# A change to a kernel

A Trainium2 kernel in raw Bass. Each change is traced through the code before it is run; then its result is given, and at the end why.

## The inputs

From the reference program:

~~~python
D_MODEL = 1024
BATCH = 1
SEQ = 256
DEPTH = 1
CHUNK = 64
EPS = 1e-6
A_HEADS = 16
A_HEAD_DIM = 64
A_WIDTH = A_HEADS * A_HEAD_DIM
LEFT_CHUNKS = 8
BAND = (LEFT_CHUNKS + 1) * CHUNK
REL_CLIP = 128
SSM_INNER = 2 * D_MODEL
SSM_HEAD_DIM = 64
SSM_HEADS = SSM_INNER // SSM_HEAD_DIM
SSM_GROUPS = 4
SSM_HPG = SSM_HEADS // SSM_GROUPS
SSM_STATE = 128
CONV_WIDTH = 4
CONV_CH = SSM_INNER + 2 * SSM_GROUPS * SSM_STATE
DT_MIN = 0.001
DT_MAX = 0.1
MEM_LEN = 256
X_HEADS = 4
X_HEAD_DIM = 256
X_WIDTH = X_HEADS * X_HEAD_DIM
N_BRANCH = 3
IN_SPLITS = (
    A_WIDTH,
    2 * A_WIDTH,
    3 * A_WIDTH,
    3 * A_WIDTH + SSM_INNER,
    3 * A_WIDTH + SSM_INNER + CONV_CH,
    3 * A_WIDTH + SSM_INNER + CONV_CH + SSM_HEADS,
    3 * A_WIDTH + SSM_INNER + CONV_CH + SSM_HEADS + X_WIDTH,
)
IN_COLS = 3 * A_WIDTH + SSM_INNER + CONV_CH + SSM_HEADS + X_WIDTH + N_BRANCH * D_MODEL
N_EXPERTS = 32
TOP_K = 4
D_EXPERT = D_MODEL
SWIGLU_LIMIT = 7.0
SWIGLU_ALPHA = 1.702
~~~

The reference program's inputs, by name, type and shape:

~~~text
x: float32 [1, 256, 1024]
mem: float32 [1, 256, 1024]
norm_mix: float32 [1, 1024]
w_in: float32 [1, 1024, 12320]
a_q_gain: float32 [1, 64]
a_k_gain: float32 [1, 64]
a_rel_bias: float32 [1, 16, 257]
conv_w: float32 [1, 4, 3072]
conv_b: float32 [1, 3072]
dt_bias: float32 [1, 32]
a_log: float32 [1, 32]
d_skip: float32 [1, 32]
ssm_norm: float32 [1, 2048]
norm_mem: float32 [1, 1024]
w_mem_kv: float32 [1, 1024, 2048]
x_q_gain: float32 [1, 256]
x_k_gain: float32 [1, 256]
w_br_a: float32 [1, 1024, 1024]
w_br_b: float32 [1, 2048, 1024]
w_br_c: float32 [1, 1024, 1024]
w_out: float32 [1, 1024, 1024]
norm_ffn: float32 [1, 1024]
w_router: float32 [1, 1024, 32]
b_router: float32 [1, 32]
w_gate: float32 [1, 32, 1024, 1024]
b_gate: float32 [1, 32, 1024]
w_up: float32 [1, 32, 1024, 1024]
b_up: float32 [1, 32, 1024]
w_down: float32 [1, 32, 1024, 1024]
b_down: float32 [1, 32, 1024]
~~~

## The kernel

This version passes the check below. Parts that the changes do not touch are left out, as marked.

~~~python
from contextlib import ExitStack
import concourse.bass as bass
from concourse import mybir
P = 128
F32 = mybir.dt.float32
F32R = mybir.dt.float32r
BF16 = mybir.dt.bfloat16
I32 = mybir.dt.int32
U32 = mybir.dt.uint32
ALU = mybir.AluOpType
ACT = mybir.ActivationFunctionType
AX = mybir.AxisListType.X
EPS = 1e-6
D = 1024
T = 256
TT = T // P
KC = D // P
NB = 512
A_HEADS, A_DIM = 16, 64
X_HEADS, X_DIM = 4, 256
MEM = 256
CHUNK = 64
REL_CLIP = 128
INNER = 2048
GROUPS, STATE, SSM_HEADS, SSM_DIM = 4, 128, 32, 64
GW = INNER // GROUPS
CONV_CH = INNER + 2 * GROUPS * STATE
CONV_T = CONV_CH // P
TAPS = 4
EXPERTS, TOP_K = 32, 4
BLK = 64
PASSES = T // BLK
LIMIT, ALPHA = 7.0, 1.702
MASKED = -1e30
LEAST = -87.0
RSQRT_SEED = 1597463007.0
SKEW = T + P
# ... lines 38 to 42 left out
BLOCKS = ([("xbc", 0), ("xbc", 1), ("q", 0), ("xbc", 2), ("xbc", 3), ("q", 1), ("xbc", 4), ("xbc", 5)]
# ... lines 44 to 49 left out
BLOCK_AT = {b: n for n, b in enumerate(BLOCKS)}
QUARTERS = 4
UNITS = QUARTERS * len(BLOCKS)
HALVES = 3
SPLITS = 4
GATES = ("gb", "ga", "gc")
def block_groups():
    out = []
    for name, i in BLOCKS:
        if name == "bb":
            if i % 2 == 1:
                out += [(name, i // 2, h) for h in range(2)]
        else:
            out += [(name, i, h) for h in range(2)]
    return out
GEMM = block_groups()
GEMM_AT = {g: n for n, g in enumerate(GEMM)}
def first(name, i=0):
    return QUARTERS * BLOCK_AT[(name, i)]
def block_end(name, i):
    return first(name, 2 * i + 1 if name == "bb" else i) + QUARTERS
def schedule():
    extra = [[] for _ in range(UNITS + 2)]
    def at(w, *step):
        extra[w].append(step)
# ... lines 75 to 108 left out
    for half in range(2):
# ... lines 110 to 129 left out
    def norm_of_heads(name, squares, sums, root, scale=()):
        for t in range(TT):
            at(squares[t], "square", name, t)
            at(sums[t], "headsum", name, t)
        at(root, "headnorm", name)
        for t, w in enumerate(scale):
            at(w, "headscale", name, t)
# ... lines 137 to 154 left out
    for slot in range(X_HEADS + 2):
# ... lines 156 to 169 left out
    for turn in range(5):
# ... lines 171 to 182 left out
N_UNITS = GROUPS * TT
POOL_UNITS = [w for w in range(QUARTERS - 1, UNITS, QUARTERS)
              if not first("z", 0) <= w < block_end("v", 1) and w < first("ba", 0)]
SCHED = schedule()
MISC_GROUPS = {"memT": 1, "hT": 1, "headT": 2, "scores2": 2, "probsT2": 2, "values2": 1, "scores": 1, "probsT": 1, "values": 1, "xsT": 1, "dtT": 1, "dt": 1, "cs": 1, "cb": 1,
               "yT": 2, "mergedT": 2, "outT": 2}
def misc_index():
    at, n = {}, 0
    for step in SCHED:
        at[step] = n
        n += MISC_GROUPS.get(step[0], 0)
        if step[0] == "ssm":
            n += 1 + step[3]
    at["tail"] = n
    at["places"] = n + TT
    at["end"] = n + 2 * TT
    return at
MISC_AT = misc_index()
def values_end(m):
    return MISC_AT[("values", m, m - A_HEADS)] + 1
def ssm_end(u):
    return MISC_AT[("ssm", u, u // TT, u % TT)] + 1 + u % TT
def hybrid_block_kernel(nc, x, mem, g_mix, w_in, w_dt, a_gains, rel_rev, conv_w, conv_b, dt_bias, a_log, d_skip,
                        g_ssm, g_mem, w_mem_kv, x_gains, w_br_a, w_br_b, w_br_c, w_out, norm_ffn, w_router,
                        b_router, w_gate, b_gate, w_up, b_up, w_down, b_down, bias_dram, out):
    with ExitStack() as ctx:
        def sb(name, shape, dt=F32):
            return ctx.enter_context(nc.sbuf_tensor(name, shape, dt))
        sems = {}
        def sem(name):
            if name not in sems:
                sems[name] = ctx.enter_context(nc.semaphore(name))
            return sems[name]
        REGION = 2048
        N_REGIONS = 14
        PART = 2 * NB
        WEIGHTS_END = N_REGIONS * REGION + HALVES * REGION + SPLITS * 2 * PART
        LOWER = 3 * D // 2
        ARENA = WEIGHTS_END + LOWER + P - SSM_HEADS
        base = (nc.sbuf_base + 31) // 32 * 32
        sb("arena", [P, ARENA + 8])
        def placed(name, shape, dt, offset):
            return nc.alloc_sbuf_tensor_at(name, shape, dt, offset=base + 4 * offset)
        S = placed("regions", [P, N_REGIONS + 7, REGION], F32, 0)
        SR = placed("regions_r", [P, N_REGIONS, REGION], F32R, 0)
        halves = placed("halves", [P, HALVES, 4, NB], F32, N_REGIONS * REGION)
        splits = placed("splits", [P, SPLITS, 2, 2, NB], F32R, (N_REGIONS + HALVES) * REGION)
        def by_token(i):
            return S[:, i].rearrange("p (t d) -> p t d", t=TT)
        def by_channel(i):
            return S[:, i].rearrange("p (c t) -> p c t", c=KC)
        def split_pair(hi, lo):
            return [SR[:, r].rearrange("p (c t) -> p c t", c=KC) for r in (hi, lo)]
# ... lines 236 to 258 left out
        x_sb, xT, h2 = by_token(3), by_channel(2), by_token(12)
        eslots = [S[:, a:a + 4].rearrange("p a (c n) -> p (a c) n", n=D) for a in (4, 8, 13, 17, 0)]
# ... lines 261 to 268 left out
        after = sb("after", [P, P])
# ... lines 270 to 278 left out
        gain2_rows = sb("gain2_rows", [P, KC])
# ... lines 280 to 335 left out
        TURNED = {"yT": (ybT, gssm_sb), "memT": (memT, gmem_sb), "hT": (hT, gain1_sb)}
        NORMS = {"q": (q_raw, A_HEADS, rs_q, 0), "k": (k_raw, A_HEADS, ss_h, 1), "kx": (kx_raw, X_HEADS, ss_h, 2),
# ... lines 338 to 341 left out
        yb, xgT = sig[:, 0], sig[:, 1].rearrange("p (c j) -> p c j", c=KC)
# ... lines 343 to 351 left out
        NPAD = PASSES * EXPERTS + 1
# ... lines 353 to 357 left out
        ps = ctx.enter_context(nc.psum_tensor("ps", [P, 8, NB], F32))
        GEMM_BANKS, EXP_BANK, MISC_BANKS = (0, 1, 2, 3), 7, (4, 5, 6)
        ACC, D_BANK = (0, 1, 2, 3), 7
        X_BANK = MISC_BANKS[MISC_AT["places"] % 3]
        G_BANK, U_BANK = (bank for bank in MISC_BANKS if bank != X_BANK)
        gemm_taken = sem("gemm_taken")
        gain2_landed = sem("gain2_landed")
        misc_ready, misc_taken = sem("misc_ready"), sem("misc_taken")
        exp_ready, exp_taken = sem("exp_ready"), sem("exp_taken")
        landed = [sem(f"half_landed{k}") for k in range(HALVES)]
        bias_landed = [sem(f"bias_landed{k}") for k in range(4)]
        hi_ready, lo_ready, lo_ready_pool = sem("rounded"), sem("rest_by_vector"), sem("rest_by_pool")
        unit_used = sem("quarter_used")
        SLOTS, LOADS = 5, 3
        MATRICES = EXPERTS * LOADS
        ROUND, ROUNDS = 5, 5
        AHEAD, TURNS = 2, ROUND * LOADS // SLOTS
        HALVED = MATRICES - LOADS
        FIRST_PIECES = (2, 2, 4, 4, 3)
        e_landed = [sem(f"expert_landed{k}") for k in range(SLOTS)]
        e_done = [sem("gate_done"), sem("up_done"), sem("down_done")]
        half_landed = [[sem(f"last_landed{k}{h}") for h in range(2)] for k in range(LOADS)]
        def landings(slot, turn):
            return 16 * (FIRST_PIECES[slot] + (turn and turn + 1))
        MISC_END = MISC_AT["end"]
        COUNT_BANK = EXP_BANK
        GEMM_END = len(GEMM)
        def pool_rests(n):
            return sum(w < n for w in POOL_UNITS)
        def quarter(w):
            m = w // 2
            return halves[:, m % HALVES, 2 * (w % 2):2 * (w % 2) + 2], splits[:, w % SPLITS, 0], splits[:, w % SPLITS, 1]
        def weight_src(name, i):
            def rows(w, c0):
                return w.rearrange("(c p) n -> p c n", p=P)[:, :, c0:c0 + NB]
# ... lines 393 to 402 left out
        def interleaved(v):
            return v.rearrange("q (p c) -> q c p", c=4)
        def expert_src(k, e):
            return (w_gate, w_up, w_down)[k][e].rearrange("(p c) n -> p c n", p=P)
        def hidden_of(v, h):
            return v.rearrange("p (m g q) -> p g m q", g=2, q=4)[:, h]
        def bias_of(h):
            return bass.AP(tensor=bias_dram.tensor, offset=h * SKEW, ap=[[1, P], [1, T]])
        def backwards(v):
            (lanes, rows), (step, n) = v.ap
            return bass.AP(tensor=v.tensor, offset=v.offset + step * (n - 1), ap=[[lanes, rows], [-step, n]])
        block = ctx.enter_context(nc.Block())
        @block.sync
        def _(sp):
            def load(m):
                name, i = BLOCKS[m // 2]
                if m >= HALVES:
                    done = 2 * (m - HALVES) + 2
                    sp.wait_ge(lo_ready, done - pool_rests(done))
                    if pool_rests(done):
                        sp.wait_ge(lo_ready_pool, pool_rests(done))
                sp.dma_start(halves[:, m % HALVES], weight_src(name, i)[:, 4 * (m % 2):4 * (m % 2) + 4])\
                    .then_inc(landed[m % HALVES], 16)
            def matrix_load(m, c0=0, c1=KC, signal=None):
                slot, chunks = m % SLOTS, slice(c0, c1)
                sp.dma_start(eslots[slot][:, chunks], expert_src(m % LOADS, m // LOADS)[:, chunks])\
                    .then_inc(signal or e_landed[slot], 16)
            def bias_loads():
                for n, rows in enumerate((b_gate, b_up, b_down)):
                    sp.dma_start(bias_raw[:, 256 * n:256 * (n + 1)], rows.rearrange("e (q c) -> (e q) c", q=4))\
                        .then_inc(sem("bias_landed_raw"), 16)
            def place_bias():
                sp.wait_ge(sem("bias_split"), 5)
                for r in range(3):
                    for q in range(4):
                        sp.dma_start(bias_parts[EXPERTS * r:EXPERTS * (r + 1), :, 256 * q:256 * (q + 1)],
                                     bias_cuts[r][q:P:4].rearrange("e (n c) -> e n c", n=3)).then_inc(sem("bias_placed"), 16)
            sp.dma_start(x_in[:, 0], x[0, 0:P]).then_inc(sem("x_landed0"), 16)
            sp.dma_start(gain1_rows, g_mix.rearrange("(c p) -> c p", p=P)).then_inc(sem("gain_landed"), 16)
            for m in range(2 * len(BLOCKS)):
# ... lines 443 to 450 left out
                if m == 2 * BLOCK_AT[("bb", 1)]:
                    sp.wait_ge(misc_ready, MISC_AT[("yT", 3)] + 2)
                    sp.dma_start(mem_sb, mem.rearrange("a (t p) d -> p (a t) d", p=P)).then_inc(sem("mem_landed"), 16)
                if m == 2 * BLOCK_AT[("gc", 0)]:
                    sp.wait_ge(sem("head_sums"), 4 * TT)
                    bias_loads()
                if m == 2 * BLOCK_AT[("gc", 1)]:
                    sp.wait_ge(misc_ready, values_end(A_HEADS + X_HEADS - 1))
                    matrix_load(0, 0, 4)
                if m == 2 * BLOCK_AT[("bc", 1)]:
# ... lines 461 to 470 left out
                if m == 2 * BLOCK_AT[("ba", 1)] + 1:
                    sp.wait_ge(misc_ready, MISC_AT[("headT", "qx", 1)] + 2)
                    matrix_load(0, 4, 8)
            sp.wait_ge(unit_used, first("bc", 1) + 4)
# ... lines 475 to 482 left out
            matrix_load(4, 0, 4)
            sp.wait_ge(sem("logits_ready"), TT)
            matrix_load(4, 4, 6)
            sp.wait_ge(sem("h2_ready"), 2 * TT)
            sp.wait_ge(sem("x_opened"), 2 * TT)
            matrix_load(4, 6, 8)
            for m in range(SLOTS, 2 * SLOTS):
                freed = m - SLOTS
                sp.wait_ge(sem("half_done"), freed + 1)
                matrix_load(m, 0, 4)
                sp.wait_ge(e_done[freed % LOADS], freed // LOADS + 1)
                matrix_load(m, 4, 8)
            def round_loads(j, n0, n1):
                for n in range(n0, n1):
                    m, freed = 2 * SLOTS + n, SLOTS + n
                    sp.wait_ge(e_done[freed % LOADS], j * ROUND + freed // LOADS + 1)
                    sp.dma_start(eslots[m % SLOTS], expert_src(m % LOADS, j * ROUND + m // LOADS))\
                        .then_inc(e_landed[m % SLOTS], 16)
            with sp.Fori(0, ROUNDS) as j:
                round_loads(j, 0, ROUND * LOADS)
            round_loads(ROUNDS, 0, HALVED - 2 * SLOTS - ROUNDS * ROUND * LOADS)
            for k in range(LOADS):
                m = HALVED + k
                sp.wait_ge(e_done[(m - SLOTS) % LOADS], (m - SLOTS) // LOADS + 1)
                for half in range(2):
                    matrix_load(m, 4 * half, 4 * half + 4, half_landed[k][half])
            sp.wait_ge(sem("passes_known"), 1)
            n_pass = sp.value_load(npass_i[0:1, 0:1], min_val=1, max_val=PASSES)
            with sp.If(n_pass > 1):
                with sp.Fori(1, n_pass) as b:
                    with sp.Fori(0, EXPERTS) as e:
                        for k in range(LOADS):
                            sp.wait_ge(sem("down_done"), b * EXPERTS + e)
                            sp.dma_start(eslots[k], expert_src(k, e)).then_inc(half_landed[k][0], 16)
            for t in range(TT):
                sp.wait_ge(sem("y_ready"), t + 1)
                sp.dma_start(out[0, t * P:(t + 1) * P, 0:NB], y_out[:, 2 * t]).then_inc(sem("y_stored"), 16)
            sp.wait_ge(sem("y_stored"), 16 * 2 * TT)
        @block.gpsimd
        def _(pool):
# ... lines 523 to 528 left out
            pool.affine_select(out=after[:], in_=ones, compare_op=ALU.is_ge, fill=0.0, base=-1,
                               pattern=[[-1, P]], channel_multiplier=1).then_inc(sem("masks"), 1)
            pool.iota(iota_i[:], pattern=[[1, BLK]], base=0, channel_multiplier=0).then_inc(sem("iota"), 1)
            pool.memset(craw[:], 0.0).then_inc(sem("craw_zero"), 1)
            ones_pairs = ones.rearrange("p (k b) -> p k b", b=2)
# ... lines 534 to 552 left out
            pool.dma_start(gain2_sb[:], norm_ffn.rearrange("(c p) -> p c", p=P),
                           allow_slow_non_contiguous=True).then_inc(gain2_landed, 16)
            pool.dma_start(gain2_rows[:], norm_ffn.rearrange("(p c) -> p c", p=P)).then_inc(gain2_landed, 16)
            for step in SCHED:
                kind = step[0]
# ... lines 558 to 565 left out
        def _(act):
            roots = [0]
            def root(width):
                roots[0] += 1
                act.wait_ge(sem("variance"), roots[0])
                act.activation(root_out[:, 0:width], root_in[:, 0:width], ACT.Sqrt).then_inc(sem("root_ready"), 1)
            def exp_group(i):
                act.wait_ge(exp_ready, i + 1)
            def load_bias(h):
                act.dma_start(bias4[:, h % 4], bias_of(h)).then_inc(bias_landed[h % 4], 16)
# ... lines 576 to 587 left out
            for step in SCHED:
# ... lines 589 to 720 left out
                elif kind == "silu":
                    j = step[1]
                    act.wait_ge(sem("conv_done"), j + 1)
                    if 2 * j < INNER // P:
                        if j >= 2:
                            act.wait_ge(misc_ready, MISC_AT[("xsT", j - 2)] + 1)
                        dst = conv_out[:, j % 2]
                    else:
# ... lines 729 to 737 left out
                elif kind == "xsT":
                    j = step[1]
                    act.wait_ge(misc_ready, MISC_AT[step] + 1)
                    act.activation(S[:, 4:6, j * 256:(j + 1) * 256],
                                   ps[:, MISC_BANKS[MISC_AT[step] % 3], :].rearrange("p (t n) -> p t n", t=TT), ACT.Copy)\
# ... lines 743 to 747 left out
                elif kind == "spread":
                    u, d = step[1], step[4]
                    exp_group(1 + 2 * u + d)
                    if u >= 2:
                        act.wait_ge(misc_ready, ssm_end(u - 2))
                    act.activation(work[:, 2 * (u % 2) + d], ps[:, EXP_BANK, :], ACT.Exp).then_inc(exp_taken, 1)
                elif kind == "ysquare":
# ... lines 755 to 759 left out
                                   accum_out=ss_y[:, t * GROUPS + g:t * GROUPS + g + 1]).then_inc(sem("y_squares"), 1)
            for t in range(TT):
                act.wait_ge(gemm_taken, GEMM_AT[("wo", 1, t)] + 1)
                act.wait_ge(sem("out_squares"), TT + t)
                act.activation(tmp[:, t], x_sb[:, t, NB:2 * NB], ACT.Square, accum_out=ss_part[:, TT + t:TT + t + 1])\
                    .then_inc(sem("out_squares"), 1)
                root(1)
                act.wait_ge(sem("second_norm"), t + 1)
                for h in range(2):
                    cols = slice(h * NB, (h + 1) * NB)
                    act.activation(h2[:, t].rearrange("q (c p) -> q c p", c=KC)[:, :, 64 * h:64 * h + 64],
                                   x_sb[:, t, cols].rearrange("q (p c) -> q c p", c=KC), ACT.Copy, scale=rs_2[:, t:t + 1]).then_inc(sem("h2_ready"), 1)
            act.wait_ge(sem("top_shifted"), 1)
            act.activation(e4, e4, ACT.Exp).then_inc(sem("top_exp"), 1)
            act.wait_ge(sem("passes_known"), 1)
            n_pass = act.value_load(npass_i[0:1, 0:1], min_val=1, max_val=PASSES)
            def expert(i):
                act.wait_ge(sem("g_ready"), i + 1)
                act.activation(sg_sb, g_sb, ACT.Sigmoid, scale=ALPHA).then_inc(sem("sg_ready"), 1)
                act.wait_ge(sem("hot_wT_ready"), i + 1)
                act.activation(hot_wT, ps[:, D_BANK, 0:T].rearrange("p (t j) -> p t j", t=TT),
                               ACT.Copy).then_inc(sem("scatter_ready"), 1)
                act.wait_ge(sem("actT_out"), i + 1)
                act.activation(actT.rearrange("p c j -> p (c j)"), ps[:, G_BANK, :], ACT.Copy)\
                    .then_inc(sem("actT_ready"), 1)
# ... lines 785 to 790 left out
            for t in range(TT):
                act.wait_ge(sem("sums_ready"), 2 * t + 2)
                act.activation(y_out[:, 2 * t + 1], ps[:, ACC[2 * t + 1], :], ACT.Copy).then_inc(sem("y_copied"), 1)
                act.wait_ge(sem("y_copied"), t + 1)
                act.dma_start(out[0, t * P:(t + 1) * P, NB:2 * NB], y_out[:, 2 * t + 1]).then_inc(sem("y_stored"), 16)
        @block.vector
        def _(dve):
            chain = [0]
            def link(ins):
                chain[0] += 1
                ins.then_inc(sem("vector_chain"), 1)
                dve.wait_ge(sem("vector_chain"), chain[0])
            misc = [0]
            roots = [0]
            def group():
                misc[0] += 1
                dve.wait_ge(misc_ready, misc[0])
                return MISC_BANKS[(misc[0] - 1) % 3]
            def variance(dst, src, width):
                roots[0] += 1
                dve.tensor_scalar(root_in[:, 0:dst.shape[1]], src, 1.0 / width, EPS, ALU.mult, ALU.add)\
                    .then_inc(sem("variance"), 1)
            def inverse_root(dst):
                n = dst.shape[1]
                v, r = root_in[:, 0:n], root_out[:, 0:n]
                dve.wait_ge(sem("root_ready"), roots[0])
                link(dve.reciprocal(dst, r))
                link(dve.tensor_tensor(r, dst, v, ALU.mult))
                link(dve.tensor_tensor(r, r, dst, ALU.mult))
                link(dve.tensor_scalar(r, r, -0.5, 1.5, ALU.mult, ALU.add))
                return dve.tensor_tensor(dst, dst, r, ALU.mult)
            def rstd(dst, src, width):
                variance(dst, src, width)
                link(inverse_root(dst))
# ... lines 825 to 1246 left out
            def add_out(t):
                n = GEMM_AT[("wo", 1, t)]
                if t == 0:
                    dve.wait_ge(sem("wo_first_tile"), 1)
                else:
                    dve.wait_ge(unit_used, UNITS)
                dve.tensor_tensor(x_sb[:, t, NB:2 * NB], x_sb[:, t, NB:2 * NB], ps[:, GEMM_BANKS[n % 4], :], ALU.add)\
                    .then_inc(gemm_taken, 1)
            def take_xT(t):
                b = group()
                dve.tensor_copy(xT[:, 4:8, t * P:(t + 1) * P], ps[:, b, :].rearrange("p (c t) -> p c t", c=4))\
                    .then_inc(misc_taken, 1)
            def norm_begin(t):
                dve.wait_ge(sem("out_squares"), TT + t + 1)
                link(dve.tensor_tensor(ss_2[:, t:t + 1], ss_part[:, t:t + 1], ss_part[:, TT + t:TT + t + 1], ALU.add))
                variance(rs_2[:, t:t + 1], ss_2[:, t:t + 1], D)
            def choose(t):
                inverse_root(rs_2[:, t:t + 1]).then_inc(sem("second_norm"), 1)
                dve.wait_ge(sem("second_norm"), t + 1)
                dve.wait_ge(sem("logits_ready"), t + 1)
                dve.scalar_tensor_tensor(out=logits[:, t], in0=ps[:, EXP_BANK, t * EXPERTS:(t + 1) * EXPERTS],
                                         scalar=rs_2[:, t:t + 1], in1=head_rows[:, 3], op0=ALU.mult, op1=ALU.add)\
                    .then_inc(sem("logits_taken"), 1)
                dve.wait_ge(sem("logits_taken"), t + 1)
                link(dve.max(mx8[:, t], logits[:, t]))
                link(dve.max_index(idx8[:, t], mx8[:, t], logits[:, t]))
                link(dve.tensor_copy(idxf[:, t], idx8[:, t]))
                link(dve.tensor_tensor(matches[:, t], iota_j[:, 0:EXPERTS].unsqueeze(1).to_broadcast(across),
                                       idxf[:, t, 0:TOP_K].unsqueeze(2).to_broadcast(across), ALU.is_equal))
                with nc.allow_low_precision(reason="sums of zeros and ones"):
                    dve.tensor_reduce(chosen_r[:, t], matches[:, t].rearrange("p k e -> p e k"), AX, ALU.add)\
                        .then_inc(sem("chosen_ready"), 1)
            def find_first(t):
                b = group()
                dve.wait_ge(sem("chosen_ready"), t + 1)
                dve.tensor_tensor(part[:, t], ps[:, b, 0:EXPERTS], chosen[:, t], ALU.mult).then_inc(misc_taken, 1)
                dve.wait_ge(misc_taken, misc[0])
                dve.tensor_scalar(hot[:, t], iota1[:], part[:, t, 0:1], None, ALU.is_equal)\
                    .then_inc(sem("hot_ready"), 1)
            def column(i):
                return slice(i, i + 1) if isinstance(i, int) else bass.ds(i, 1)
            def find(i):
                for t in range(TT):
                    dve.tensor_scalar(hot[:, t], iota_j[:], place4[:, t, column(i)], None, ALU.is_equal)\
                        .then_inc(sem("hot_ready"), 1)
            def take_gathered(n):
                dve.wait_ge(sem("gather_ready"), n)
                dve.tensor_tensor(xgT, ps[:, X_BANK, :].rearrange("p (c j) -> p c j", c=KC),
                                  gain2_rows[:].unsqueeze(2).to_broadcast([P, KC, BLK]), ALU.mult)\
                    .then_inc(sem("xg_ready"), 1)
            def take_pick(i):
                dve.wait_ge(sem("picks_ready"), 3)
                dve.tensor_copy(pick[0:96], picks[0:96, column(i)].to_broadcast([96, BLK])).then_inc(sem("pick_ready"), 1)
            add_out(0)
            take_xT(0)
            norm_begin(0)
            choose(0)
            add_out(1)
            take_xT(1)
            norm_begin(1)
            find_first(0)
            choose(1)
            dve.tensor_tensor(e4, mx8[:, :, 0:TOP_K], mx8[:, :, 0:1].to_broadcast([P, TT, TOP_K]), ALU.subtract)\
                .then_inc(sem("top_shifted"), 1)
            find_first(1)
            dve.wait_ge(sem("counts_ready"), 1)
            dve.tensor_reduce(cmax, ps[:, COUNT_BANK, 0:EXPERTS], AX, ALU.max).then_inc(sem("counts_taken"), 1)
            dve.wait_ge(sem("counts_taken"), 1)
            link(dve.tensor_scalar(over, steps_b[:], cmax, None, ALU.is_lt))
# ... lines 1316 to 1332 left out
            for p in range(PASSES):
                cols = slice(p * EXPERTS, (p + 1) * EXPERTS)
                dve.tensor_scalar(place4[:, :, cols], part, -1.0 - BLK * p, None, ALU.add).then_inc(sem("vector_chain"), 1)
                dve.tensor_copy(weight4[:, :, cols], wts).then_inc(sem("vector_chain"), 1)
            dve.wait_ge(sem("vector_chain"), chain[0])
            dve.wait_ge(sem("passes_known"), 1)
            n_pass = dve.value_load(npass_i[0:1, 0:1], min_val=1, max_val=PASSES)
            def expert(i, ahead=True, picked=False):
                if not picked:
                    take_pick(i)
                for t in range(TT):
                    dve.tensor_scalar(hot_w[:, t], iota2[:], place4[:, t, column(i)], weight4[:, t, column(i)],
                                      ALU.is_equal, ALU.mult).then_inc(sem("hot_w_ready"), 1)
                if ahead:
                    dve.wait_ge(sem("gather_ready"), i + 1)
                    find(i + 1)
                dve.wait_ge(sem("gate_done"), i + 1)
                dve.tensor_scalar(g_sb, ps[:, G_BANK, :], LIMIT, None, ALU.min).then_inc(sem("g_ready"), 1)
                dve.wait_ge(sem("sg_ready"), i + 1)
                dve.wait_ge(sem("g_ready"), i + 1)
                dve.tensor_tensor(gu_sb, g_sb, sg_sb, ALU.mult).then_inc(sem("gu_ready"), 1)
                dve.wait_ge(sem("up_done"), i + 1)
                dve.tensor_scalar(u_sb, ps[:, U_BANK, :], LIMIT, -LIMIT, ALU.min, ALU.max).then_inc(sem("u_ready"), 1)
                dve.wait_ge(sem("u_ready"), i + 1)
                dve.wait_ge(sem("gu_ready"), i + 1)
                dve.scalar_tensor_tensor(out=act_sb.rearrange("q (c p) -> q c p", c=4),
                                         in0=interleaved(u_sb), scalar=1.0, in1=interleaved(gu_sb),
                                         op0=ALU.add, op1=ALU.mult).then_inc(sem("act_ready"), 1)
                if ahead:
                    take_gathered(i + 2)
                dve.wait_ge(sem("down_done"), i + 1)
                dve.tensor_copy(yb, ps[:, D_BANK, :]).then_inc(sem("yb_ready"), 1)
            expert(0, picked=True)
            with dve.Fori(1, EXPERTS - 1) as e:
                expert(e)
            expert(EXPERTS - 1, ahead=False)
            with dve.If(n_pass > 1):
                with dve.Fori(1, n_pass) as b:
                    with dve.Fori(0, EXPERTS) as e:
                        i = b * EXPERTS + e
                        dve.wait_ge(sem("gather_ready"), i)
                        find(i)
                        take_gathered(i + 1)
                        expert(i, ahead=False)
            for t in range(TT):
                dve.wait_ge(sem("sums_ready"), 2 * t + 1)
                dve.tensor_copy(y_out[:, 2 * t], ps[:, ACC[2 * t], :]).then_inc(sem("y_ready"), 1)
        @block.tensor
        def _(pe):
            misc = [0]
            def group():
                n = misc[0]
                misc[0] += 1
                if n >= 3:
                    pe.wait_ge(misc_taken, n - 2)
                return MISC_BANKS[n % 3]
            def exp_bank(n):
                if n >= 1:
                    pe.wait_ge(exp_taken, n)
                return EXP_BANK
            def turn(dst, src):
                return pe.transpose(dst, src, ident[:])
            def by_columns(src, c2):
                b = group()
                for j in range(2):
                    for t in range(TT):
                        last = turn(ps[:, b, j * T + t * P:j * T + (t + 1) * P],
                                    src(t)[:, (2 * c2 + j) * P:(2 * c2 + j + 1) * P])
                last.then_inc(misc_ready, 1)
            def three_passes(out, lhs, rhs, start, stop):
                pe.matmul(out, lhs[0], rhs[0], start=start, stop=False, skip_group_check=True)
                pe.matmul(out, lhs[1], rhs[0], start=False, stop=False, skip_group_check=True)
                return pe.matmul(out, lhs[0], rhs[1], start=False, stop=stop, skip_group_check=True)
            def router(t, half):
                for c in range(4 * half, 4 * half + 4):
                    last = pe.matmul(ps[:, EXP_BANK, t * EXPERTS:(t + 1) * EXPERTS], xT[:, c, t * P:(t + 1) * P],
                                     wr_sb[:, c], start=(c == 0 and t == 0), stop=(c == KC - 1), skip_group_check=True)
                return last
# ... lines 1411 to 1414 left out
            for step in SCHED:
# ... lines 1416 to 1601 left out
                elif kind == "ssm":
# ... lines 1603 to 1612 left out
                    for r in range(8):
                        hc = slice(g * GW + r * SSM_DIM, g * GW + (r + 1) * SSM_DIM)
                        last = pe.matmul(ps[:, b, r * SSM_DIM:(r + 1) * SSM_DIM],
                                         work[:, 2 * (u % 2) + r // 4, (r % 4) * P:(r % 4 + 1) * P], xdt[t][:, hc],
                                         start=True, stop=True)
                    last.then_inc(misc_ready, 1)
                elif kind == "yT":
                    pe.wait_ge(sem("y_normed"), TT)
# ... lines 1621 to 1630 left out
            def second_tile(q):
                w = first("wo", 1) + q
                hi, lo = quarter(w)[1:]
                b = GEMM_BANKS[GEMM_AT[("wo", 1, 1)] % 4]
                for c in range(2):
                    k = 2 * q + c
                    last = three_passes(ps[:, b, :], (mergedT[0][:, k, P:T], mergedT[1][:, k, P:T]),
                                        (hi[:, c], lo[:, c]), k == 0, k == KC - 1)
                last.then_inc(unit_used, 1)
            def turn_out(t):
                b = group()
                pe.wait_ge(gemm_taken, GEMM_AT[("wo", 1, t)] + 1)
                for c in range(4):
                    last = turn(ps[:, b, c * P:(c + 1) * P], x_sb[:, t, (4 + c) * P:(5 + c) * P])
                last.then_inc(misc_ready, 1)
            def last_logits(t):
                pe.wait_ge(misc_taken, MISC_AT["tail"] + t + 1)
                router(t, 1).then_inc(sem("logits_ready"), 1)
            def gather(t0=0, t1=TT):
                for t in range(t0, t1):
                    for c in range(KC):
                        last = pe.matmul(ps[:, X_BANK, c * BLK:(c + 1) * BLK], h2[:, t, c * P:(c + 1) * P], hot[:, t],
                                         start=(t == 0 and c == 0), stop=(t == TT - 1), skip_group_check=True)
                if t1 == TT:
                    last.then_inc(sem("gather_ready"), 1)
            def open_sum(t, h):
                pe.matmul(ps[:, ACC[2 * t + h], :], ident[:], x_sb[:, t, h * NB:(h + 1) * NB], start=True, stop=False,
                          skip_group_check=True).then_inc(sem("x_opened"), 1)
            second_tile(0)
            second_tile(1)
            turn_out(0)
            pe.wait_ge(misc_taken, MISC_AT[("outT",)] + 2)
            pe.wait_ge(sem("router_scaled"), 1)
            pe.wait_ge(exp_taken, 1 + 2 * N_UNITS)
# ... lines 1665 to 1673 left out
            pe.wait_ge(sem("chosen_ready"), 1)
            pe.matmul(ps[:, b, 0:EXPERTS], upto_r[:], chosen_r[:, 0], start=True, stop=True).then_inc(misc_ready, 1)
            pe.wait_ge(gemm_taken, GEMM_END)
            open_sum(1, 0)
# ... lines 1678 to 1681 left out
            pe.wait_ge(sem("h2_ready"), 2)
            pe.wait_ge(misc_taken, MISC_AT["places"] + 1)
            gather(0, 1)
            open_sum(0, 1)
            pe.wait_ge(sem("chosen_ready"), 2)
            pe.matmul(ps[:, b, 0:EXPERTS], upto_r[:], chosen_r[:, 1], start=False, stop=True, skip_group_check=True)\
                .then_inc(misc_ready, 1)
            pe.wait_ge(sem("logits_taken"), TT)
            for t in range(TT):
# ... lines 1691 to 1696 left out
            def scatter(n, signal=None):
                pe.wait_ge(sem("yb_ready"), n + 1)
                for t in range(TT):
                    for h in range(2):
                        rows = slice(64 * h, 64 * h + 64)
                        last = pe.matmul(ps[:, ACC[2 * t + h], :], hot_wT[rows, t], yb[rows], start=False, stop=False,
                                         skip_group_check=True)
                        if signal is not None:
                            last.then_inc(signal, 1)
# ... lines 1706 to 1711 left out
            n_pass = pe.value_load(npass_i[0:1, 0:1], min_val=1, max_val=PASSES)
            def gate_or_up(i, k, pieces, halves_done=False):
                bank = (G_BANK, U_BANK)[k]
                for slot, c0, c1, landed_at, count in pieces:
                    pe.wait_ge(landed_at, count)
                    for c in range(c0, c1):
                        for h in range(2):
                            last = pe.matmul(ps[64 * h:64 * h + 64, bank, :].rearrange("j (m q) -> j m q", q=4),
                                             xgT[:, c], hidden_of(eslots[slot][:, c], h),
                                             start=c == 0, stop=c == KC - 1, skip_group_check=True)
                        if c == KC // 2 - 1:
                            if halves_done:
                                last.then_inc(sem("half_done"), 1)
                            pe.wait_ge(sem("pick_ready"), i + 1)
                            for h in range(2):
                                pe.matmul(ps[64 * h:64 * h + 64, bank, :].rearrange("j (m q) -> j m q", q=4),
                                          pick[0:96], hidden_of(bias_parts[0:96, k], h),
                                          start=False, stop=False, skip_group_check=True)
                last.then_inc(e_done[k], 1)
            def turn_places(i):
                pe.wait_ge(sem("hot_w_ready"), i * TT + TT)
                for t in range(TT):
                    last = turn(ps[:, D_BANK, t * P:(t + 1) * P], hot_w[:, t].rearrange("p r j -> p (r j)"))
                last.then_inc(sem("hot_wT_ready"), 1)
            def turn_activation(i):
                pe.wait_ge(sem("act_ready"), i + 1)
                for c in range(4):
                    last = turn(ps[:, G_BANK, c * P:(c + 1) * P], act_sb[:, c * P:(c + 1) * P])
                last.then_inc(sem("actT_out"), 1)
            def down(i, pieces, halves_done=False):
                pe.wait_ge(sem("actT_ready"), i + 1)
                pe.wait_ge(sem("scatter_ready"), i + 1)
# ... lines 1744 to 1755 left out
                last.then_inc(e_done[2], 1)
            def keep_warm(n):
                for c in range(n):
                    pe.matmul(ps[:, X_BANK, c % KC * BLK:(c % KC + 1) * BLK], h2[:, 0, c % KC * P:(c % KC + 1) * P],
                              hot[:, 0], start=True, stop=True, skip_group_check=True)
            def expert(i, loads, ahead=True, halves_done=(False, False, False)):
                pe.wait_ge(sem("xg_ready"), i + 1)
                gate_or_up(i, 0, loads[0], halves_done[0])
                scatter(i)
                turn_places(i)
                gate_or_up(i, 1, loads[1], halves_done[1])
                if ahead:
                    pe.wait_ge(sem("hot_ready"), i * TT + 2 * TT)
                    gather(0, 1)
                    turn_activation(i)
                    gather(1, 2)
                else:
                    keep_warm(KC)
                    turn_activation(i)
                    keep_warm(KC // 2)
                down(i, loads[2], halves_done[2])
            def whole(m, j=0):
                slot, turn = m % SLOTS, m // SLOTS
                return [(slot, 0, KC, e_landed[slot], landings(slot, turn) + 16 * TURNS * j)]
            for e in range(AHEAD):
                expert(e, [whole(LOADS * e + k) for k in range(LOADS)],
                       halves_done=[LOADS * e + k < SLOTS for k in range(LOADS)])
            with pe.Fori(0, ROUNDS) as j:
                for r in range(ROUND):
                    e = AHEAD + r
                    expert(j * ROUND + e, [whole(LOADS * e + k, j) for k in range(LOADS)])
            for e in range(AHEAD + ROUNDS * ROUND, EXPERTS - 1):
                expert(e, [whole(LOADS * e + k) for k in range(LOADS)])
            expert(EXPERTS - 1, [[((HALVED + k) % SLOTS, 4 * half, 4 * half + 4, half_landed[k][half], 16)
                                  for half in range(2)] for k in range(LOADS)], ahead=False)
            with pe.If(n_pass > 1):
                with pe.Fori(1, n_pass) as b:
                    with pe.Fori(0, EXPERTS) as e:
                        i = b * EXPERTS + e
                        pe.wait_ge(sem("hot_ready"), i * TT + TT)
                        gather()
                        expert(i, [[(k, 0, KC, half_landed[k][0], ((b - 1) * EXPERTS + e + 2) * 16)] for k in range(LOADS)],
                               ahead=False)
            scatter(n_pass * EXPERTS, sem("sums_ready"))
def kernel(**inputs):
    import numpy as np
    import concourse.bacc as bacc
    from concourse.bass_utils import run_bass_kernel_spmd
    src = {k: np.asarray(v) for k, v in inputs.items()}
    one = {k: v[0] for k, v in src.items() if k not in ("x", "mem")}
    def columns(v):
        return np.ascontiguousarray(v.reshape(-1, P).T)
    args = {
        "x": src["x"], "mem": src["mem"], "g_mix": one["norm_mix"], "w_in": one["w_in"],
        "w_dt": np.ascontiguousarray(one["w_in"][:, DT0:DT0 + SSM_HEADS]),
        "a_gains": np.stack([np.concatenate([one["a_q_gain"]] * 2), np.concatenate([one["a_k_gain"]] * 2)], 1),
        "rel_rev": np.ascontiguousarray(one["a_rel_bias"][:, ::-1]),
        "conv_w": np.ascontiguousarray(one["conv_w"].reshape(TAPS, CONV_T, P).transpose(2, 1, 0)),
        "conv_b": columns(one["conv_b"]), "dt_bias": one["dt_bias"], "a_log": one["a_log"], "d_skip": one["d_skip"],
        "g_ssm": columns(one["ssm_norm"]), "g_mem": columns(one["norm_mem"]), "w_mem_kv": one["w_mem_kv"],
        "x_gains": np.concatenate([columns(one["x_q_gain"]), columns(one["x_k_gain"])], 1),
        "w_br_a": one["w_br_a"], "w_br_b": one["w_br_b"], "w_br_c": one["w_br_c"], "w_out": one["w_out"],
        "norm_ffn": one["norm_ffn"], "w_router": one["w_router"], "b_router": one["b_router"],
        "w_gate": one["w_gate"], "b_gate": one["b_gate"], "w_up": one["w_up"], "b_up": one["b_up"],
        "w_down": one["w_down"], "b_down": one["b_down"],
    }
    nc = bacc.Bacc("TRN2", target_bir_lowering=False, num_devices=1)
    arrays, aps = {}, []
    for name, a in args.items():
        a = np.ascontiguousarray(a)
        arrays["in_" + name] = a
        aps.append(nc.dram_tensor("in_" + name, a.shape, mybir.dt.from_np(a.dtype), kind="ExternalInput").ap())
    aps.append(nc.dram_tensor("bias_rows", (A_HEADS, P * (SKEW + 1)), F32).ap())
    aps.append(nc.dram_tensor("out_0", (1, T, D), F32, kind="ExternalOutput").ap())
    hybrid_block_kernel(nc, *aps)
    r = run_bass_kernel_spmd(nc, [arrays], core_ids=[0])
    return r.results[0]["out_0"]
~~~

## The check

Each version is built for the chip and then run in the instruction-level simulator with its race detector on. The run must end, and the outputs must be finite and agree with the reference within bounds. A version can fail by a data race, a semaphore race, a deadlock, NaN or inf, wrong values, a read of memory that it has not written, or a refusal by the build. The simulator fills memory that was never written with NaN and refuses most reads of bytes that still belong to an earlier tile.

## Change 1, to the kernel above

~~~diff
--- before.py
+++ after.py
@@ -371,14 +371,15 @@
         SLOTS, LOADS = 5, 3
         MATRICES = EXPERTS * LOADS
         ROUND, ROUNDS = 5, 5
-        AHEAD, TURNS = 2, ROUND * LOADS // SLOTS
-        HALVED = MATRICES - LOADS
+        AHEAD, TURNS = 4, ROUND * LOADS // SLOTS
+        HALVED = MATRICES - 2 * LOADS
         FIRST_PIECES = (2, 2, 4, 4, 3)
         e_landed = [sem(f"expert_landed{k}") for k in range(SLOTS)]
         e_done = [sem("gate_done"), sem("up_done"), sem("down_done")]
-        half_landed = [[sem(f"last_landed{k}{h}") for h in range(2)] for k in range(LOADS)]
+        half_landed = [[sem(f"last_landed{k}{h}") for h in range(2)] for k in range(2 * LOADS)]
+        again_landed = [sem(f"again_landed{k}") for k in range(LOADS)]
         def landings(slot, turn):
-            return 16 * (FIRST_PIECES[slot] + (turn and turn + 1))
+            return 16 * (FIRST_PIECES[slot] + 2 * min(turn, 2) + max(turn - 2, 0))
         MISC_END = MISC_AT["end"]
         COUNT_BANK = EXP_BANK
         GEMM_END = len(GEMM)
@@ -486,7 +487,7 @@
             sp.wait_ge(sem("h2_ready"), 2 * TT)
             sp.wait_ge(sem("x_opened"), 2 * TT)
             matrix_load(4, 6, 8)
-            for m in range(SLOTS, 2 * SLOTS):
+            for m in range(SLOTS, 3 * SLOTS):
                 freed = m - SLOTS
                 sp.wait_ge(sem("half_done"), freed + 1)
                 matrix_load(m, 0, 4)
@@ -494,14 +495,13 @@
                 matrix_load(m, 4, 8)
             def round_loads(j, n0, n1):
                 for n in range(n0, n1):
-                    m, freed = 2 * SLOTS + n, SLOTS + n
+                    m, freed = 3 * SLOTS + n, 2 * SLOTS + n
                     sp.wait_ge(e_done[freed % LOADS], j * ROUND + freed // LOADS + 1)
                     sp.dma_start(eslots[m % SLOTS], expert_src(m % LOADS, j * ROUND + m // LOADS))\
                         .then_inc(e_landed[m % SLOTS], 16)
             with sp.Fori(0, ROUNDS) as j:
                 round_loads(j, 0, ROUND * LOADS)
-            round_loads(ROUNDS, 0, HALVED - 2 * SLOTS - ROUNDS * ROUND * LOADS)
-            for k in range(LOADS):
+            for k in range(2 * LOADS):
                 m = HALVED + k
                 sp.wait_ge(e_done[(m - SLOTS) % LOADS], (m - SLOTS) // LOADS + 1)
                 for half in range(2):
@@ -513,7 +513,7 @@
                     with sp.Fori(0, EXPERTS) as e:
                         for k in range(LOADS):
                             sp.wait_ge(sem("down_done"), b * EXPERTS + e)
-                            sp.dma_start(eslots[k], expert_src(k, e)).then_inc(half_landed[k][0], 16)
+                            sp.dma_start(eslots[k], expert_src(k, e)).then_inc(again_landed[k], 16)
             for t in range(TT):
                 sp.wait_ge(sem("y_ready"), t + 1)
                 sp.dma_start(out[0, t * P:(t + 1) * P, 0:NB], y_out[:, 2 * t]).then_inc(sem("y_stored"), 16)
@@ -763,6 +763,12 @@
                 act.wait_ge(sem("out_squares"), TT + t)
                 act.activation(tmp[:, t], x_sb[:, t, NB:2 * NB], ACT.Square, accum_out=ss_part[:, TT + t:TT + t + 1])\
                     .then_inc(sem("out_squares"), 1)
+                if t == 1:
+                    n_misc = MISC_AT["tail"] + t
+                    act.wait_ge(misc_ready, n_misc + 1)
+                    act.activation(xT[:, 4:8, t * P:(t + 1) * P],
+                                   ps[:, MISC_BANKS[n_misc % 3], :].rearrange("p (c t) -> p c t", c=4), ACT.Copy)\
+                        .then_inc(misc_taken, 1)
                 root(1)
                 act.wait_ge(sem("second_norm"), t + 1)
                 for h in range(2):
@@ -1256,6 +1262,9 @@
                 b = group()
                 dve.tensor_copy(xT[:, 4:8, t * P:(t + 1) * P], ps[:, b, :].rearrange("p (c t) -> p c t", c=4))\
                     .then_inc(misc_taken, 1)
+            def left_to_scalar():
+                misc[0] += 1
+                dve.wait_ge(misc_taken, misc[0])
             def norm_begin(t):
                 dve.wait_ge(sem("out_squares"), TT + t + 1)
                 link(dve.tensor_tensor(ss_2[:, t:t + 1], ss_part[:, t:t + 1], ss_part[:, TT + t:TT + t + 1], ALU.add))
@@ -1290,20 +1299,22 @@
                     dve.tensor_scalar(hot[:, t], iota_j[:], place4[:, t, column(i)], None, ALU.is_equal)\
                         .then_inc(sem("hot_ready"), 1)
             def take_gathered(n):
-                dve.wait_ge(sem("gather_ready"), n)
-                dve.tensor_tensor(xgT, ps[:, X_BANK, :].rearrange("p (c j) -> p c j", c=KC),
-                                  gain2_rows[:].unsqueeze(2).to_broadcast([P, KC, BLK]), ALU.mult)\
-                    .then_inc(sem("xg_ready"), 1)
+                for half in range(2):
+                    chunks = slice(4 * half, 4 * half + 4)
+                    dve.wait_ge(sem("gather_ready"), 2 * n - 1 + half)
+                    dve.tensor_tensor(xgT[:, chunks], ps[:, X_BANK, :].rearrange("p (c j) -> p c j", c=KC)[:, chunks],
+                                      gain2_rows[:, chunks].unsqueeze(2).to_broadcast([P, 4, BLK]), ALU.mult)\
+                        .then_inc(sem("xg_ready"), 1)
             def take_pick(i):
                 dve.wait_ge(sem("picks_ready"), 3)
                 dve.tensor_copy(pick[0:96], picks[0:96, column(i)].to_broadcast([96, BLK])).then_inc(sem("pick_ready"), 1)
             add_out(0)
+            norm_begin(0)
             take_xT(0)
-            norm_begin(0)
             choose(0)
             add_out(1)
-            take_xT(1)
             norm_begin(1)
+            left_to_scalar()
             find_first(0)
             choose(1)
             dve.tensor_tensor(e4, mx8[:, :, 0:TOP_K], mx8[:, :, 0:1].to_broadcast([P, TT, TOP_K]), ALU.subtract)\
@@ -1344,7 +1355,7 @@
                     dve.tensor_scalar(hot_w[:, t], iota2[:], place4[:, t, column(i)], weight4[:, t, column(i)],
                                       ALU.is_equal, ALU.mult).then_inc(sem("hot_w_ready"), 1)
                 if ahead:
-                    dve.wait_ge(sem("gather_ready"), i + 1)
+                    dve.wait_ge(sem("gather_ready"), 2 * i + 2)
                     find(i + 1)
                 dve.wait_ge(sem("gate_done"), i + 1)
                 dve.tensor_scalar(g_sb, ps[:, G_BANK, :], LIMIT, None, ALU.min).then_inc(sem("g_ready"), 1)
@@ -1370,7 +1381,7 @@
                 with dve.Fori(1, n_pass) as b:
                     with dve.Fori(0, EXPERTS) as e:
                         i = b * EXPERTS + e
-                        dve.wait_ge(sem("gather_ready"), i)
+                        dve.wait_ge(sem("gather_ready"), 2 * i)
                         find(i)
                         take_gathered(i + 1)
                         expert(i, ahead=False)
@@ -1651,8 +1662,8 @@
                     for c in range(KC):
                         last = pe.matmul(ps[:, X_BANK, c * BLK:(c + 1) * BLK], h2[:, t, c * P:(c + 1) * P], hot[:, t],
                                          start=(t == 0 and c == 0), stop=(t == TT - 1), skip_group_check=True)
-                if t1 == TT:
-                    last.then_inc(sem("gather_ready"), 1)
+                        if t == TT - 1 and c % 4 == 3:
+                            last.then_inc(sem("gather_ready"), 1)
             def open_sum(t, h):
                 pe.matmul(ps[:, ACC[2 * t + h], :], ident[:], x_sb[:, t, h * NB:(h + 1) * NB], start=True, stop=False,
                           skip_group_check=True).then_inc(sem("x_opened"), 1)
@@ -1715,6 +1726,8 @@
                 for slot, c0, c1, landed_at, count in pieces:
                     pe.wait_ge(landed_at, count)
                     for c in range(c0, c1):
+                        if k == 0 and c == KC // 2:
+                            pe.wait_ge(sem("xg_ready"), 2 * i + 2)
                         for h in range(2):
                             last = pe.matmul(ps[64 * h:64 * h + 64, bank, :].rearrange("j (m q) -> j m q", q=4),
                                              xgT[:, c], hidden_of(eslots[slot][:, c], h),
@@ -1759,7 +1772,7 @@
                     pe.matmul(ps[:, X_BANK, c % KC * BLK:(c % KC + 1) * BLK], h2[:, 0, c % KC * P:(c % KC + 1) * P],
                               hot[:, 0], start=True, stop=True, skip_group_check=True)
             def expert(i, loads, ahead=True, halves_done=(False, False, False)):
-                pe.wait_ge(sem("xg_ready"), i + 1)
+                pe.wait_ge(sem("xg_ready"), 2 * i + 1)
                 gate_or_up(i, 0, loads[0], halves_done[0])
                 scatter(i)
                 turn_places(i)
@@ -1779,22 +1792,24 @@
                 return [(slot, 0, KC, e_landed[slot], landings(slot, turn) + 16 * TURNS * j)]
             for e in range(AHEAD):
                 expert(e, [whole(LOADS * e + k) for k in range(LOADS)],
-                       halves_done=[LOADS * e + k < SLOTS for k in range(LOADS)])
+                       halves_done=[LOADS * e + k < 2 * SLOTS for k in range(LOADS)])
             with pe.Fori(0, ROUNDS) as j:
                 for r in range(ROUND):
                     e = AHEAD + r
                     expert(j * ROUND + e, [whole(LOADS * e + k, j) for k in range(LOADS)])
-            for e in range(AHEAD + ROUNDS * ROUND, EXPERTS - 1):
+            for e in range(AHEAD + ROUNDS * ROUND, HALVED // LOADS):
                 expert(e, [whole(LOADS * e + k) for k in range(LOADS)])
-            expert(EXPERTS - 1, [[((HALVED + k) % SLOTS, 4 * half, 4 * half + 4, half_landed[k][half], 16)
-                                  for half in range(2)] for k in range(LOADS)], ahead=False)
+            def in_halves(k):
+                return [((HALVED + k) % SLOTS, 4 * half, 4 * half + 4, half_landed[k][half], 16) for half in range(2)]
+            for e in range(HALVED // LOADS, EXPERTS):
+                expert(e, [in_halves(LOADS * e + k - HALVED) for k in range(LOADS)], ahead=e < EXPERTS - 1)
             with pe.If(n_pass > 1):
                 with pe.Fori(1, n_pass) as b:
                     with pe.Fori(0, EXPERTS) as e:
                         i = b * EXPERTS + e
                         pe.wait_ge(sem("hot_ready"), i * TT + TT)
                         gather()
-                        expert(i, [[(k, 0, KC, half_landed[k][0], ((b - 1) * EXPERTS + e + 2) * 16)] for k in range(LOADS)],
+                        expert(i, [[(k, 0, KC, again_landed[k], ((b - 1) * EXPERTS + e + 1) * 16)] for k in range(LOADS)],
                                ahead=False)
             scatter(n_pass * EXPERTS, sem("sums_ready"))
 def kernel(**inputs):
~~~

### Trace

1. Hunks in order.
- Constants: `AHEAD` 2 to 4, `HALVED` 93 to 90, `half_landed` 3 to 6 pairs, new `again_landed`, new `landings`.
- Sync: matrices 5..14 in two pieces, rounds from 15, six last matrices in halves, repeated passes signal `again_landed`.
- Scalar: at t == 1 it copies a misc bank into `xT[:, 4:8, 128:256]` and increments `misc_taken`.
- Vector: `left_to_scalar` replaces `take_xT(1)`; `norm_begin(0)` moves ahead of `take_xT(0)`; `take_gathered` reads `X_BANK` in two halves; waits on `gather_ready` double.
- Tensor: `gather` signals at c == 3 and c == 7 of the last t; `gate_or_up` and `expert` wait on doubled `xg_ready`; the expert loops are re-cut.

2. Is any expert matrix skipped or loaded twice? The slots take m = 0..4, then `range(SLOTS, 3 * SLOTS)` gives 5..14. The rounds give m = 15 + n + 15j, with n in 0..14 and j in 0..4, so 15..89. The last loop gives 90..95. The removed remainder would be 90 - 15 - 75 = 0 loads. On the tensor side, experts 0..3 use m 0..11, the loop 4..28 uses 12..86, expert 29 uses 87..89, and experts 30 and 31 use 90..95. The counts agree.

3. Do the landing counts agree? Slot 2, m = 12 is turn 2: 4 + 2 + 2 = 8 pieces, and the formula gives 4 + 2*2 = 8. At j = 1, m = 27 is turn 5: 8 + 3 = 11; the loop adds `16 * TURNS * j` = 48, which is three pieces. Expert 29, m = 87, is turn 17: 4 + 4 + 15 = 23 pieces, equal to two two-piece turns and fifteen single loads after the first four. No mismatch is left.

4. Can a load overwrite a live slot, or wait for ever? Sync waits for `half_done` up to freed + 1 = 10. `LOADS * e + k < 2 * SLOTS` marks m = 0..9 within the first four experts, which is ten increments for gate and up as printed; the ones in `down` are in its partly omitted body. Round load n = 0, j = 0: m = 15, freed = 10, waiting for `e_done[1] >= 4`, the up of expert 3. Last, m = 95 waits for `e_done[0] >= 31`, the gate of expert 30, whose m = 90 was issued earlier with its own semaphore pair. No cycle appears.

5. Do repeated passes count correctly? At b = 1, e = 0 the wait is `((b - 1) * EXPERTS + e + 1) * 16` = 16, the first increment of `again_landed`. The earlier half loads no longer share that semaphore. Consistent.

6. Is Scalar's new copy ordered? Let n be `MISC_AT["tail"]`. Group n + 1 is turned out by the tensor engine, then `act.wait_ge(misc_ready, n_misc + 1)` waits for n + 2, and the bank is (n + 1) % 3, the one `turn_out(1)` uses. 512 columns viewed as four by 128 match `xT[:, 4:8, 128:256]`. Scalar may read PSUM and write SBUF. `last_logits(1)` waits for `misc_taken` at n + 2, so it reads the finished copy.

7. Can the two engines' `misc_taken` increments be confused? Vector's `take_xT(0)` brings n + 1. `last_logits(0)` needs n + 1, and `choose(0)` waits for `logits_ready` before `add_out(1)` is issued. `turn_out(1)` waits for that `gemm_taken`, and Scalar waits for `turn_out(1)`. So Scalar's n + 2 follows n + 1. `left_to_scalar` waits for n + 2 before `find_first(0)` makes n + 3. The order is a chain of waits.

8. Does the reordered tail deadlock? `norm_begin(0)` needs Scalar's square of tile 0, which needs only `add_out(0)`. `norm_begin(1)` needs the square of tile 1, which Scalar issues before its misc wait. `turn_out(1)` needs `add_out(1)`, already issued. Lines 1665–1673 and 1678–1681 are left out, so where the second turn-out sits is not printed; no printed line makes it depend on `left_to_scalar`. The slot 4 load over `xT` (region 2) waits for `logits_ready` at TT, after the reader.

9. Does doubling `gather_ready` and `xg_ready` count right? The first gather reaches 2; `take_gathered(1)` waits for 1, then 2. Expert 0 waits for `xg_ready` 1, then 2 before c = 4. Expert 15 waits for 31 and 32. Vector's `find(i + 1)` waits for 2i + 2, both signals of gather i + 1, so `hot` is no longer being read. `xgT` is rewritten after `up_done` i + 1, past both of its readers. In value the split is right.

10. Is the bank access itself separated? `X_BANK` is one bank: `c * BLK:(c + 1) * BLK` for c = 0..7 covers all 512 fp32 columns, on 128 partitions. In `gather`, t = 1, the matmul c = 3 carries `last.then_inc(sem("gather_ready"), 1)`, and the tensor engine goes straight on to c = 4, 5, 6, 7, writing columns 256..511 of the same bank. No wait stands between c = 3 and c = 4.

11. What does Vector do then? `dve.wait_ge(sem("gather_ready"), 2 * n - 1 + half)` with half = 0 passes at 2n - 1, which is the c = 3 signal. `tensor_tensor` then reads columns 0..255 of `ps[:, X_BANK, :]` on all 128 partitions. Its only order with c = 4..7 is the next wait, on 2n, which comes after this read. Columns are disjoint, so no byte is shared. Does that suffice? The Trainium skill's PSUM page says a TensorE write and a VectorE read of one bank and quadrant collide even at disjoint columns, that hardware does not stall, and that the reader mostly gets wrong data. Here all four quadrants are common.

12. Could timing always keep them apart? In the steady loop Vector issues `act_ready` and then `take_gathered(i + 2)`. The tensor engine waits for `act_ready`, does `turn_activation`, then `gather(1, 2)`. Vector is normally already parked on 2n - 1 when c = 3 finishes, so its read starts while the four remaining matmuls write. Before the change the only signal came after c = 7, so the whole bank was finished before the read. The removed wait was the thing that separated the two engines.

13. Do other places have the same shape? `keep_warm` also writes `X_BANK`, but after `gate_or_up(i, 0, ...)` has waited for `xg_ready` 2i + 2, so both reads are over. `gather(0, 1)` for the next expert follows the same wait. `D_BANK` alternates through `hot_wT_ready`, `scatter_ready` and `yb_ready`. Scalar's misc bank in step 6 is not written again until `misc_taken` passes it. Only the split gather overlaps.

14. Weighing: the load schedule, counts, scalar copy and semaphore chain close. What remains is an unordered TensorE write and VectorE read of one PSUM bank on the same partitions, arising at every expert in the steady loop. The forecast is that the check reports it as a bank conflict. The doubt is whether the detector compares banks or only bytes; at byte level nothing overlaps and the version would be expected to run through.

Verdict before the run: it fails with a data race (chance of passing: 27 in 100).

### Result

The version failed with a data race.

~~~text
PsumBankConflict: PSUM bank conflict (core 0): DVE READ(ps) and the earlier PE WRITE(ps) both use PSUM bank 6, partitions 0-31, and nothing orders them: the earlier instruction is PE instruction #2627 and engine DVE is only synchronized with PE instructions through #2623.
Prior Instruction I-6474 :  PE Matmult out=[dt.float32@ps_set+3520:[[4096, 128], [1, 64]]] in=[dt.float32@craw_set+128:[[1040, 128], [1, 64]], dt.float32@regions_49_set+26496:[[43008, 128], [1, 128]]] start_tensor_calc=False stop_tensor_calc=True tile_size=(128, 128) tile_position=(0, 0)  update:S[gather_ready]++1
Current Instruction I-3153 : DVE TensorTensor wait:S[gather_ready]>=1 out=[dt.float32@sig_set+512:[[1024, 128], [1, 256]]] in=[dt.float32@ps_set+3072:[[4096, 128], [1, 256]], dt.float32@gain2_rows_set:[[8, 128], [1, 4], [0, 64]]] op=AluOpType.mult  update:S[xg_ready]++1
~~~

## Trying a fix

Steps 10 and 11 found it: PE #2627 is the c = 7 matmul, DVE is synchronized only through #2623, c = 3, by `gather_ready` >= 1, both in bank 6. Vector must wait for 2n before its first read; the printed bank assignments leave no bank spare.

~~~diff
--- before.py
+++ after.py
@@ -1302,5 +1302,5 @@
                 for half in range(2):
                     chunks = slice(4 * half, 4 * half + 4)
-                    dve.wait_ge(sem("gather_ready"), 2 * n - 1 + half)
+                    dve.wait_ge(sem("gather_ready"), 2 * n)
                     dve.tensor_tensor(xgT[:, chunks], ps[:, X_BANK, :].rearrange("p (c j) -> p c j", c=KC)[:, chunks],
                                       gain2_rows[:, chunks].unsqueeze(2).to_broadcast([P, 4, BLK]), ALU.mult)\
~~~

Both reads now follow the c = 7 signal of gather n, and the next write to `X_BANK` follows `xg_ready` 2i + 2, so the bank never has two users. Counts stay two per gather, and `gate_or_up` may still begin on the first four chunks. The wait closes no cycle: gather n needs neither half of take n. What remains is a second fault later in the expert loops or repeated passes, whose printed counts agree. Chance of passing: 88 in 100.

The patched version passed the check.

The run confirms that waiting for 2n before both reads passes the check; it was not run on a chip. The patch cures the fault, since both reads now follow c = 7 of their gather. It gives up the overlap of the first read with c = 4 to 7, so no printed wait now ends at the c = 3 signal, although every count of 2n still includes it. The two-part write of `xgT` and the doubled `xg_ready` stay.

## Why change 1 failed

The rule that decides the case goes by bank and partitions, not by columns: the Trainium skill's PSUM page has a TensorE write and a VectorE read of one bank and quadrant colliding even at disjoint columns. Before the change, `gather` signalled only after its loops, under `if t1 == TT`; TensorE completes its matmuls in order, so that count covered the whole bank.

On a chip the harm comes whenever the two accesses overlap: the skill page reports `PSUM_COLLISION` and mostly wrong data for the reader.

The trace in hindsight. The forecast was right. Steps 10 and 11 decided it.

Step 4 is false in "ten increments for gate and up as printed": with m = 0 to 9, gate and up give seven (m = 0, 1, 3, 4, 6, 7, 9), and the other three belong to `down`, whose body is partly left out. Step 12's "normally already parked" is a guess about timing; the message needs only a missing order. It met the pair at the first read, `gather_ready` >= 1.

Step 8's "needs only `add_out(0)`" is too narrow, since Scalar's square of tile 0 also waits for `out_squares` at TT; the change leaves that wait as it was. Step 8 rested partly on left-out lines, and the patched version ran through without a deadlock. The failing run settles step 14's doubt: between two engines in PSUM the detector compares banks and partitions, not bytes.

To carry over. When TensorE is made to signal part-way through its writes to a PSUM bank so that VectorE or ScalarE can start early, check that no later matmul can write that bank in the same 32-partition quadrant until the other engine's access is over; disjoint columns do not separate two engines.
